# A change to a kernel

A Trainium2 kernel in Tile. Each change is traced through the code before it is run; then its result is given, and at the end why.

## The inputs

From the reference program:

~~~python
D_MODEL = 1024
BATCH = 1
SEQ = 256
DEPTH = 2
D_FF = 2816
FFN_RES_SCALE = 0.5
RMS_EPS = 1e-6
PLE_DIM = 256
QBLK = 128
A_HEADS = 8
A_KV_HEADS = 2
A_GROUP = A_HEADS // A_KV_HEADS
A_HEAD_DIM = 64
WINDOW = 128
B_HEADS = 8
B_Q_LORA = 256
B_KV_LORA = 128
B_NOPE_DIM = 64
B_ROPE_DIM = 32
B_V_DIM = 64
ROPE_THETA = 10000.0
C_HEADS = 16
C_HEAD_DIM = 64
FORGET_BIAS_CENTER = 3.0
N_EVEN = (DEPTH + 1) // 2
N_ODD = DEPTH // 2
EVEN_IN_SPLITS = (A_HEADS * A_HEAD_DIM, A_KV_HEADS * A_HEAD_DIM, A_KV_HEADS * A_HEAD_DIM, B_Q_LORA, B_KV_LORA, B_ROPE_DIM)
EVEN_IN_DIM = A_HEADS * A_HEAD_DIM + 2 * A_KV_HEADS * A_HEAD_DIM + B_Q_LORA + B_KV_LORA + B_ROPE_DIM
EVEN_MIX_DIM = A_HEADS * A_HEAD_DIM + B_HEADS * B_V_DIM
ODD_MIX_DIM = C_HEADS * C_HEAD_DIM
ODD_IN_DIM = 3 * ODD_MIX_DIM + C_HEADS
DEPTH_2 = 1
N_MEM = 256
EPS = 1e-6
NEG = -1e30
MOBA_HEADS = 8
MOBA_HD = 64
MOBA_WIDTH = MOBA_HEADS * MOBA_HD
MOBA_BLOCK = 256
MOBA_TOPK = 3
Q_CHUNK = 128
GMLP_GROUPS = 8
def setup_inputs(seed=0):
    out = dict(first_inputs(seed))
    for name, value in second_inputs(seed + 1).items():
        if name != "x":
            out[name + "_2"] = value
    return out
def setup_inputs(seed=0):
    import zlib
    import numpy as np
    out = dict(_drawn_inputs(seed))
    spreads = {}
    factors = {'ple_norm': 2.811,
     'ev_sinks': 3.7,
     'ev_cq_norm': 4.412,
     'ev_ckv_norm': 3.123,
     'norm_mix_g_2': 4.866,
     'gmlp_norm_g_2': 8.0,
     'norm_xa_g_2': 8.0,
     'norm_mem_g_2': 8.0,
     'norm_ffn_g_2': 30.88,
     'final_g_2': 31.968}
    for name, (base, spread) in spreads.items():
        noise = np.random.default_rng([zlib.crc32(name.encode()), seed]).standard_normal(out[name].shape)
        drawn = base * np.exp(spread * noise) if base else spread * noise
        out[name] = __import__('jax').numpy.asarray(drawn.astype(out[name].dtype))
    for name, factor in factors.items():
        out[name] = (out[name] * factor).astype(out[name].dtype)
    return out
~~~

## The kernel

This version passes the check below. Parts that the changes do not touch are left out, as marked.

~~~python
import numpy as np
import concourse.bass as bass
import concourse.tile as tile
from concourse import mybir
F = mybir.dt.float32
R = mybir.dt.float32r
I32 = mybir.dt.int32
U32 = mybir.dt.uint32
I16 = mybir.dt.int16
B16 = mybir.dt.bfloat16
H16 = mybir.dt.float16
AF = mybir.ActivationFunctionType
OP = mybir.AluOpType
AX = mybir.AxisListType
D = 1024
# ... lines 16 to 18 left out
EPS = 1e-6
# ... lines 20 to 50 left out
def close(units):
    out, wait = [], 0.0
    for u in units:
        if u.fn is None:
# ... lines 55 to 64 left out
class Body:
# ... lines 66 to 68 left out
    def sb(self, shape, dt, tag, bufs=1):
        return self.pool.tile(shape, dt, name=tag, tag=tag, bufs=bufs)
    def slot(self, tag, bufs, n, dt=F):
        return self.sb([128, n], dt, tag, bufs)
    def short(self, dt=F):
        return self.slot("s", 10, 512, dt)
    def ps(self, shape, tag):
        bufs = 2 if tag[0] == "a" else 1
        full = self.psum.tile([128, 512], F, name=tag, tag=tag, bufs=bufs)
        n = int(np.prod(shape[1:]))
        v = full[:shape[0], :n]
        if len(shape) == 3:
            v = v.rearrange("p (a b) -> p a b", a=shape[1])
        elif len(shape) == 4:
            v = v.rearrange("p (a b c) -> p a b c", a=shape[1], b=shape[2])
        return v
    def defer(self, fn, wait=0.0):
        self.pending.append((self.end + wait, fn))
    def mm3(self, out, xh, xl, wh, wl, start, stop):
        t = self.nc.tensor
        t.matmul(out, xh, wh, start=start, stop=False)
        t.matmul(out, xh, wl, start=False, stop=False)
        t.matmul(out, xl, wh, start=False, stop=stop)
    def lin(self, t, key, nk, cols, getx, tag, done, group=None):
        w = sum(c[1] for c in cols)
        per = group or max(1, PIECE // w)
        st = {}
        for k0 in range(0, nk, per):
            ks = list(range(k0, min(nk, k0 + per)))
            def fn(wv, ks=ks):
                if ks[0] == 0:
                    st["ps"] = self.ps([128, w], tag)
                for (wh, wl), k in zip(wv, ks):
                    xh, xl = getx(k)
                    self.mm3(st["ps"], xh, xl, wh, wl, k == 0, k == nk - 1)
                if ks[-1] == nk - 1:
                    self.defer(lambda: done(st["ps"]))
            yield Unit(fn, 3 * w * len(ks) / 2380.0, [(key, k, tuple(cols)) for k in ks])
    def lin2(self, t, key, nk, getx, tags, done, last_split=True):
        st = {}
        n = nk - 2 if last_split else nk
        for k in range(n):
            def fn(wv, k=k):
                if k == 0:
                    st[0], st[1] = self.ps([128, 512], tags[0]), self.ps([128, 512], tags[1])
                xh, xl = getx(k)
                for hf in range(2):
                    self.mm3(st[hf], xh, xl, wv[hf][0], wv[hf][1], k == 0, k == nk - 1)
                if k == nk - 1:
                    self.defer(lambda: (done(0, st[0]), done(1, st[1])))
            yield Unit(fn, 1.28, [(key, k, ((0, 512),)), (key, k, ((512, 512),))])
        if not last_split:
            return
        for hf in range(2):
            def fn(wv, hf=hf):
                if nk == 2:
                    st[hf] = self.ps([128, 512], tags[hf])
                for i, k in enumerate((nk - 2, nk - 1)):
                    xh, xl = getx(k)
# ... lines 128 to 158 stand in the diff
        for j in range(n):
            nc.tensor.transpose(tp[:, j, :], src[:, 128 * j:128 * j + 128], self.ident)
        if gain is None:
            if scale is None:
                nc.scalar.activation(dh, tp, AF.Copy)
                nc.vector.tensor_tensor(dl, tp, dh.bitcast(F), op=OP.subtract)
            else:
                nc.scalar.activation(dh, tp, AF.Copy, scale=scale)
                nc.vector.scalar_tensor_tensor(dl, tp, scale, dh.bitcast(F), op0=OP.mult, op1=OP.subtract)
        else:
            for j in range(n):
                nc.scalar.activation(dh[:, j, :], tp[:, j, :], AF.Copy, scale=gain[:, j:j + 1])
            for j in range(n):
                nc.vector.scalar_tensor_tensor(dl[:, j, :], tp[:, j, :], gain[:, j:j + 1],
                                               dh[:, j, :].bitcast(F), op0=OP.mult, op1=OP.subtract)
    def prime(self, fn):
        x = self.sb([128, 1], F, "prime")
# ... lines 176 to 189 stand in the diff
            def run(_):
                gains = self.gfin if name == "fin" else self.gcols
                s = self.h[t] if src is None else src(t)
                self.split_T(s[:, 512 * hf:512 * hf + 512], 4, self.xH[t][:, 4 * hf:4 * hf + 4, :],
                             self.xL[t][:, 4 * hf:4 * hf + 4, :], f"{tags[hf]}{t}",
# ... lines 195 to 203 stand in the diff
                self.prime(fn)
        if name in EARLY:
            yield Unit(part(0), 0.43, back=[(2, SOON[0]), (1, SOON[1])])
            yield Unit(part(1), 0.43, back=[(2, SOON[2])])
        else:
            yield gap(pre)
            yield Unit(part(0), 0.43)
            yield Unit(part(1), 0.43)
        yield Unit(stats, 0.0)
        yield gap(post)
    def ffn(self, t, key, normname):
        nc = self.nc
        yield from self.norm(t, normname, fn=None if key == "ffa0" else AF.Silu)
        act = {}
        aT = {}
        acc = {}
        def gu(c):
            def done(ps):
                w = self.short()
                sg = w[:, :256]
                nc.scalar.activation(sg, ps[:, :256], AF.Silu, scale=self.rs[t])
                act[c] = w[:, 256:512]
                nc.vector.scalar_tensor_tensor(act[c], ps[:, 256:], self.rs[t], sg, op0=OP.mult, op1=OP.mult)
            return list(self.lin(t, key + "gu", 8, [(256 * c, 256), (FF + 256 * c, 256)], self.getx(t), f"m{t}", done))
        def tr(c):
            w = cut(self.short(R), 128)
            aT[c] = w[:, :2], w[:, 2:]
            self.split_T(act.pop(c), 2, *aT[c], f"p{t}")
        def dn(c):
            last = c == NCH - 1
            for i in range(2):
                def fn(wv, i=i):
                    if c == 0 and i == 0:
                        acc[0], acc[1] = self.ps([128, 512], f"a{t}"), self.ps([128, 512], f"a{t}")
                    h, l = aT[c]
                    for j in range(2):
                        k, hf = (j, i) if last else (i, j)
                        self.mm3(acc[hf], h[:, k, :], l[:, k, :], wv[j][0], wv[j][1],
                                 c == 0 and k == 0, last and k == 1)
                    if last:
                        hs = self.h[t][:, 512 * i:512 * i + 512]
                        nc.vector.scalar_tensor_tensor(hs, acc[i], 0.5, hs, op0=OP.mult, op1=OP.add)
                if last:
                    b = [(key + "dn", 2 * c + j, ((512 * i, 512),)) for j in range(2)]
                else:
                    b = [(key + "dn", 2 * c + i, ((512 * j, 512),)) for j in range(2)]
                yield Unit(fn, 1.28, b)
        for c in range(NCH):
            us = gu(c)
            if c > 0:
# ... lines 254 to 272 left out
    def ple(self, t, i):
# ... lines 274 to 284 left out
        ns = list(self.norm(t, f"ple_norm{i}", tags="mp", half=True))
        yield ns[0]
        yield from self.lin2(t, f"plep{i}", 2, lambda k: (pp["H"][:, k, :], pp["L"][:, k, :]),
                             (f"a{t}", f"a{t}"), pdone)
        yield from ns[1:]
        def gdone(hf):
            def done(ps):
                th = self.sb([128, 512], F, "rope", 2)
                nc.scalar.activation(th, ps, AF.Tanh, scale=self.hr[t])
                nc.vector.scalar_tensor_tensor(th, th, 1.0, pp[hf], op0=OP.add, op1=OP.mult)
                hs = self.h[t][:, 512 * hf:512 * hf + 512]
                nc.vector.scalar_tensor_tensor(hs, th, 0.5, hs, op0=OP.mult, op1=OP.add)
            return done
        for hf in range(2):
            yield from self.lin(t, f"pleg{i}", 8, [(512 * hf, 512)], self.getx(t), f"{'mp'[hf]}{t}", gdone(hf))
    def attn(self, t, nh, nk, qk, v, hd, out, scale, mask, sink=None, cq=None, tags=("p", "m")):
# ... lines 301 to 306 left out
        def scores(g):
            def fn(_):
                s = [cut(self.short(), K) for _ in range(nk)]
                sm = self.sb([128, 6, 4], F, "sm", 4)
                mx, neg, den = sm[:, 0], sm[:, 1], sm[:, 2]
                for b in range(0, 4, hb):
# ... lines 313 to 317 left out
                    for j in range(b, b + hb):
                        m, o, i = mask(4 * g + j), s[j // hb][:, j % hb, :], ps[:, j - b, :]
                        if m is None:
                            m = self.mask[:, :128].unsqueeze(1).to_broadcast([128, nk, 128])
                            o, i = cut(o, 128), cut(i, 128)
                        nc.vector.tensor_tensor_reduce(
                            out=o, in0=i, in1=m, op0=OP.add, op1=OP.max, scale=scale, scalar=-3e38,
                            accum_out=mx[:, j:j + 1])
                    k = slice(b, b + hb)
                    if sink is not None:
                        nc.vector.tensor_tensor(mx[:, k], mx[:, k], sink(g)[:, k], op=OP.max)
                    if cq is not None:
                        nc.vector.tensor_tensor(sm[:, 3, k], mx[:, k], cq(g)[:, k], op=OP.add)
# ... lines 331 to 333 left out
                if sink is not None:
# ... lines 335 to 337 left out
        def exps(g, b):
            def fn(_):
                s, sm = st[g]
                neg, den = sm[:, 1], sm[:, 2]
                for j in range(b, b + hb):
                    e = s[j // hb][:, j % hb, :]
                    nc.scalar.activation(e, e, AF.Exp, bias=neg[:, j:j + 1], accum_out=den[:, j:j + 1])
                if sink is not None and b + hb == 4:
                    nc.scalar.activation(sm[:, 4], sm[:, 3], AF.Exp)
                    nc.gpsimd.tensor_tensor(den, den, sm[:, 4], op=OP.add)
# ... lines 348 to 356 left out
        def trans(g):
            def fn(_):
                s, _ = st[g]
                pT = []
                for i, b in enumerate(range(0, 4, hb)):
# ... lines 362 to 365 left out
                    p = self.sb([128, 512], F, "pTs", 4).rearrange("p (a b c) -> p a b c", a=hb, b=nk)
# ... lines 367 to 402 left out
            yield [W[g]]
            yield [T[g]]
            yield [P[g]]
    def outT(self, t, c0=0):
        return lambda c, n: (self.xH[t][:, c0 + c:c0 + c + n, :], self.xL[t][:, c0 + c:c0 + c + n, :])
    def rope(self, src, dst, t, cs, nh, half, eng):
        nc = self.nc
        s4 = src.rearrange("p n (u f) -> p n u f", u=2)
        d4 = dst.rearrange("p n (u f) -> p n u f", u=2)
        tmp = self.sb([128, 512], F, "rope", 2)
        t4 = tmp[:, :nh * 2 * half].rearrange("p (n u f) -> p n u f", n=nh, u=2)
        cb = cs[:, 0].unsqueeze(1).to_broadcast([128, nh, half])
        sb = cs[:, 1].unsqueeze(1).to_broadcast([128, nh, half])
        for u in range(2):
            eng.tensor_tensor(t4[:, :, u, :], s4[:, :, 1 - u, :], sb, op=OP.mult)
            nc.vector.tensor_tensor(d4[:, :, u, :], s4[:, :, u, :], cb, op=OP.mult)
        nc.vector.tensor_tensor(d4[:, :, 0, :], d4[:, :, 0, :], t4[:, :, 0, :], op=OP.subtract)
        nc.vector.tensor_tensor(d4[:, :, 1, :], d4[:, :, 1, :], t4[:, :, 1, :], op=OP.add)
    def heads_T(self, src, w, n, dst, tag):
        nc = self.nc
        tp = self.ps([128, n, 128], tag)
        for j in range(n):
            nc.tensor.transpose(tp[:w, j, :], src[:, j, :], self.ident)
        nc.scalar.activation(dst, tp[:w], AF.Copy)
    def residual(self, t):
        def done(hf, ps):
            hs = self.h[t][:, 512 * hf:512 * hf + 512]
            self.nc.vector.tensor_tensor(hs, ps, hs, op=OP.add)
        return done
    def even(self, t):
        nc = self.nc
        yield from self.norm(t, "mix_norm0")
        V = self.ev.setdefault(t, {})
        def e1(ps):
            V["kt"] = self.slot("KT", 2, 2048)
            V["vs"] = self.slot("V", 2, 1024)
            V["ex"] = self.slot("E", 2, 1024)
            V["c1"] = self.slot("C1", 2, 1040)
            V["c2"] = self.slot("C2", 2, 1040)
            V["kcatT"] = cut(V["kt"][:, :1024], 128)
            V["v"] = V["kt"][:, 1024:1536]
            V["akT"] = cut(V["kt"][:, 1536:1664], 128)
            V["av"] = V["kt"][:, 1664:1792]
            V["aqT"] = cut(V["vs"][:, :512], 128)
            V["e0"] = V["vs"][:, 512:928]
            V["aq"], V["qr"], V["ak"] = V["ex"][:, :512], V["ex"][:, 512:768], V["ex"][:, 768:896]
            V["qcat"], V["kcat"] = cut(V["c1"][:, :768], 96), cut(V["c2"][:, :768], 96)
            nc.scalar.activation(V["ak"], ps[:, :128], AF.Copy, scale=self.rs[t])
            nc.scalar.activation(V["av"], ps[:, 128:], AF.Copy, scale=self.rs[t])
# ... lines 452 to 461 stand in the diff
            nc.vector.tensor_copy(V["kcat"][:, :, 64:], kr.to_broadcast([128, 8, 32]))
        def e2(ps):
            nc.scalar.activation(V["aq"], ps, AF.Copy, scale=self.rs[t])
        def lora_T(_):
            V["lH"], V["lL"] = (cut(self.short(R)[:, :384], 128) for _ in range(2))
            self.split_T(V["e0"], 3, V["lH"], V["lL"], f"p{t}", gain=self.gcols[:, 96:99])
        def akT(_):
            self.heads_T(V["ak"].unsqueeze(1), 128, 1, V["akT"], f"a{t}")
        def uq0(ps):
            nc.scalar.activation(V["qcat"][:, :, :64], ps.rearrange("p (h d) -> p h d", h=8), AF.Copy, scale=V["rq"])
        def uq1(ps):
            qr = V["qr"]
            nc.scalar.activation(qr, ps, AF.Copy, scale=V["rq"])
            self.rope(qr.rearrange("p (h d) -> p h d", h=8), V["qcat"][:, :, 64:], t, self.csB[t], 8, 16, nc.vector)
        def aqT(_):
            self.heads_T(V["aq"].rearrange("p (n w) -> p n w", n=4), 128, 4, V["aqT"], f"p{t}")
        def kv(hf, ps):
            if hf == 0:
                nc.scalar.activation(V["kcat"][:, :, :64], ps.rearrange("p (h d) -> p h d", h=8), AF.Copy,
                                     scale=V["rkv"])
            else:
                nc.scalar.activation(V["v"], ps, AF.Copy, scale=V["rkv"])
        def aqk(h):
            g, j = divmod(h, 4)
            q = V["aqT"][64 * g:64 * g + 64, j, :]
            return q, [self.ev[c]["akT"][64 * g:64 * g + 64, 0, :] for c in range(t + 1)]
        a = list(self.attn(
            t, 8, t + 1, aqk, lambda h: [self.ev[c]["av"][:, 64 * (h // 4):64 * (h // 4) + 64] for c in range(t + 1)],
            64, self.outT(t), 0.125,
            mask=lambda h: self.alibi[:, h, 128 * (1 - t):], sink=lambda g: self.sinks[:, 4 * g:4 * g + 4],
            tags=("p", "a")))
        def catT(nm, hf):
            def fn(_):
                if nm == "qcat":
                    V["qcatT", hf] = cut(self.short(), 128)
                    d = V["qcatT", hf]
                else:
                    d = V["kcatT"][:, 4 * hf:4 * hf + 4, :]
                self.heads_T(V[nm][:, 4 * hf:4 * hf + 4, :], 96, 4, d[:96], f"{'pm'[nm == 'kcat']}{t}")
            return Unit(fn, 0.5)
        b = list(self.attn(
            t, 8, t + 1, lambda h: (V["qcatT", h // 4][:96, h % 4, :],
                                    [self.ev[c]["kcatT"][:96, h, :] for c in range(t + 1)]),
            lambda h: [self.ev[c]["v"][:, 64 * h:64 * h + 64] for c in range(t + 1)],
            64, self.outT(t, 4), 96.0 ** -0.5, mask=lambda h: self.mask[:, 128 * (1 - t):]))
        x = self.getx(t)
        def lx(k):
            return V["lH"][:, k], V["lL"][:, k]
        u1, u2, u0 = (list(self.lin(t, "ev_in", 8, [c], x, f"{tag}{t}", done)) for c, tag, done in
                      (((416, 256), "p", e1), ((672, 512), "m", e2), ((0, 416), "m", e0)))
# ... lines 512 to 519 left out
        cT = {(nm, hf): catT(nm, hf) for nm in ("qcat", "kcat") for hf in range(2)}
        cT["qcat", 0].deps.append((uq[1], 2.2))
        cT["kcat", 0].deps.append((ukv[0], 1.0))
        for hf in range(2):
# ... lines 524 to 531 left out
    def sb_later(self, V, key, shape, tag, bufs):
        def get():
            if key not in V:
                V[key] = self.sb(shape, F, tag, bufs)
            return V[key]
        return get
    def odd(self, t):
        nc = self.nc
        yield from self.norm(t, "mix_norm1")
        V = self.od.setdefault(t, {})
        def fdone(ps):
            w = self.sb([128, 5, 16], F, "fw")
            nc.vector.scalar_tensor_tensor(w[:, 0], ps, self.rs[t], self.bf, op0=OP.mult, op1=OP.add)
            nc.vector.scalar_tensor_tensor(w[:, 1], w[:, 0], -1.0, w[:, 0], op0=OP.mult, op1=OP.max)
            nc.scalar.activation(w[:, 2], w[:, 1], AF.Exp, scale=-1.0)
            nc.scalar.activation(w[:, 3], w[:, 2], AF.Ln, bias=1.0)
            V["lf"] = self.sb([128, 16], F, "lf", 2)
# ... lines 549 to 551 left out
        def cat(nm, hf, w):
            def done(ps):
                if hf == 0:
                    V[nm] = cut(self.slot("C1" if nm == "q" else "C2", 2, 1040), 65)
                    if nm == "q":
                        nc.gpsimd.memset(V[nm][:, :, 64:], -8.0)
                nc.scalar.activation(V[nm][:, 8 * hf:8 * hf + 8, :64], ps.rearrange("p (h d) -> p h d", h=8), AF.Copy,
                                     scale=self.rs[t])
            return done
        def vdone(hf):
            def done(ps):
                if hf == 0:
                    V["v"] = self.slot("V", 2, 1024)
                nc.scalar.activation(V["v"][:, 512 * hf:512 * hf + 512], ps, AF.Copy, scale=self.rs[t])
            return done
        def cum(_):
# ... lines 568 to 573 left out
            V["c"] = self.sb([128, 16], F, "fc", 2)
            nc.vector.tensor_copy(V["c"], ps)
            nc.vector.tensor_copy(V["k"][:, :, 64:], V["c"].unsqueeze(2))
        def catT(nm, g):
            def fn(_):
                if nm == "q":
                    V["qT", g] = cut(self.slot("qT", 4, 512), 128)
                    d = V["qT", g]
                else:
                    if g == 0:
                        V["kT"] = cut(self.slot("KT", 2, 2048), 128)
                    d = V["kT"][:, 4 * g:4 * g + 4, :]
                self.heads_T(V[nm][:, 4 * g:4 * g + 4, :], 65, 4, d[:65], f"p{t}")
            return Unit(fn, 0.5)
        def outs(c, n):
            if c >= 4:
                return self.xH[t][:, c:c + n, :], self.xL[t][:, c:c + n, :]
            if c == 0:
                w = cut(self.slot("ao", 2, 1024, R), 128)
                V["oH"], V["oL"] = w[:, :4], w[:, 4:]
            return V["oH"][:, c:c + n, :], V["oL"][:, c:c + n, :]
        def ox(k):
            return (V["oH"][:, k], V["oL"][:, k]) if k < 4 else (self.xH[t][:, k, :], self.xL[t][:, k, :])
        x = self.getx(t)
        k0, k1, q0, q1, v0, v1 = (list(self.lin(t, "od_in", 8, [(c, 512)], x, f"m{t}", done)) for c, done in
                                  ((1024, cat("k", 0, 65)), (1536, cat("k", 1, 65)), (0, cat("q", 0, 65)),
                                   (512, cat("q", 1, 65)), (2048, vdone(0)), (2560, vdone(1))))
        b = list(self.attn(
            t, 16, t + 1, lambda h: (V["qT", h // 4][:65, h % 4, :],
                                     [self.od[c]["kT"][:65, h, :] for c in range(t + 1)]),
            lambda h: [self.od[c]["v"][:, 64 * h:64 * h + 64] for c in range(t + 1)],
            64, outs, 0.125, mask=lambda h: self.mask[:, 128 * (1 - t):],
            cq=lambda g: V["c"][:, 4 * g:4 * g + 4], tags=("p", "a")))
        S0, S1, W0, T0, P0, S2, W1, T1, P1, S3, W2, T2, P2, W3, T3, P3 = b
        kT, qT = ([catT(nm, g) for g in range(4)] for nm in "kq")
        for g, S in enumerate((S0, S1, S2, S3)):
            S[0].deps += [(kT[g], 1.0), (qT[g], 1.0)]
        yield from k0
        yield Unit(cum, 0.1)
        yield from [*q0[:2], kT[0], *q0[2:], kT[1], *k1[:2], qT[0], k1[2], *S0, k1[3], qT[1], q1[0], *S1, *q1[1:3], kT[2], q1[3],
                    kT[3], v0[0], qT[2], *W0, v0[1], *S2, *v0[2:], *W1, v1[0], *T0, v1[1], *P0, v1[2], *T1, v1[3], *P1, qT[3],
                    *S3, *W2, *T2, *P2, *W3, *T3, *P3]
        yield gap(0.6)
        yield from self.lin2(t, "od_out", 8, ox, (f"a{t}", f"a{t}"), self.residual(t))
    def memkv(self, t):
        nc = self.nc
        V = self.xa.setdefault(t, {})
        gi = GAINS.index("norm_mem_g_2") * 8
        def load(_):
            V["mem"] = self.slot("C2", 2, 1040)[:, :1024]
            w = self.slot("C1", 2, 1040)
            V["kT"], V["v"] = cut(w[:, :512], 128), w[:, 512:1024]
# ... lines 626 to 634 stand in the diff
                             gain=self.gcols[:, gi + 4 * hf:gi + 4 * hf + 4])
            return fn
        def kdone(ps):
            V["kn"] = cut(self.sb([128, 512], F, "rope", 2), 128)
            nc.scalar.activation(V["kn"].rearrange("p a b -> p (a b)"), ps, AF.Copy, scale=V["rm"])
        def vdone(ps):
            nc.scalar.activation(V["v"], ps, AF.Copy, scale=V["rm"])
        def kT(_):
            self.heads_T(V["kn"], 128, 4, V["kT"], f"p{t}")
        def x(k):
            return tuple(m[:, k % 4, :] for m in V["m"][k // 4])
        return ([Unit(load, 0.0)], [Unit(stats, 0.0)], [Unit(half(0), 0.5), Unit(half(1), 0.5)],
                list(self.lin(t, "xa_kv", 8, [(0, 512)], x, f"m{t}", kdone)), Unit(kT, 0.5),
                list(self.lin(t, "xa_kv", 8, [(512, 512)], x, f"m{t}", vdone)))
    def fin1(self, t):
        nc = self.nc
        fin_g = {}
        def load(_):
# ... lines 653 to 666 stand in the diff
            nc.vector.tensor_scalar(self.h[t], self.h[t], fin_g["r"], None, op0=OP.mult)
        ns = list(self.norm(t, "fin"))
        return [Unit(load, 0.0)] + ns[:3] + [Unit(stats, 0.0)] + ns[4:], [Unit(scale, 0.0), self.mark(t, "fin1")]
    def mix2(self, t):
        nc = self.nc
        V = self.m2.setdefault(t, {})
        ns, late = self.fin1(t)
        yield from ns
        x = self.getx(t)
        def qk(nm):
            def done(ps):
                if nm == "k":
                    V["c1"], V["c2"] = self.slot("C1", 2, 1040), self.slot("C2", 2, 1040)
                    V["kt"], V["vs"] = self.slot("KT", 2, 2048), self.slot("V", 2, 1024)
                    V["ex"] = self.slot("E", 2, 1024)
                    V["kT"], V["v"], V["ga"] = cut(V["kt"][:, :512], 128), V["kt"][:, 512:1024], V["kt"][:, 1024:]
                    V["gb"], V["v_"], V["u"] = V["vs"], V["ex"][:, :512], V["ex"][:, 512:]
                    V["qT"] = cut(self.slot("qT", 4, 512), 128)
                w = V["c1" if nm == "q" else "c2"]
                raw = w[:, :512]
                nc.scalar.activation(raw, ps, AF.Copy, scale=self.rs[t])
                V[nm] = w[:, 512:1024]
                self.rope(raw.rearrange("p (h d) -> p h d", h=8), V[nm].rearrange("p (h d) -> p h d", h=8), t,
                          self.csM[t], 8, 32, nc.vector)
            return done
        def qkT(nm):
            def fn(_):
                self.heads_T(V[nm].rearrange("p (n w) -> p n w", n=4), 128, 4, V[nm + "T"], f"p{t}")
            return Unit(fn, 0.5)
        def vdone(ps):
            nc.scalar.activation(V["v"], ps, AF.Copy, scale=self.rs[t])
        def gelu(nm):
# ... lines 699 to 707 stand in the diff
        yield from late
        yield from ks[2:]
        yield from self.lin(t, "in2", 8, [(0, 512)], x, f"m{t}", qk("q"))
        def outs(c, n):
            if "oH" not in V:
                w = cut(self.slot("ao", 2, 1024, R), 128)
                V["oH"], V["oL"] = w[:, :4], w[:, 4:]
            return V["oH"][:, c:c + n], V["oL"][:, c:c + n]
        def mqk(h):
            o, j = divmod(h, 4)
            return V["qT"][64 * o:64 * o + 64, j, :], [self.m2[c]["kT"][64 * o:64 * o + 64, j, :] for c in range(t + 1)]
        a = list(self.attn(
            t, 8, t + 1, mqk, lambda h: [self.m2[c]["v"][:, 64 * h:64 * h + 64] for c in range(t + 1)],
            64, outs, 0.125, mask=lambda h: self.mask[:, 128 * (1 - t):], tags=("p", "a")))
        def sgu(_):
            ps = self.ps([128, 8, 64], f"a{t}")
            for g in range(8):
                nc.tensor.matmul(ps[:, g, :], self.wsT[:, g, :], V["v_"][:, 64 * g:64 * g + 64], start=True, stop=True)
            y = V["u"].rearrange("p (g d) -> p g d", g=8)
            z = cut(self.sb([128, 512], F, "rope", 2), 64)
            nc.vector.tensor_tensor(z, ps, self.bs.unsqueeze(2).to_broadcast([128, 8, 64]), op=OP.add)
            nc.vector.tensor_tensor(y, z, y, op=OP.mult)
        def gT(_):
            w = cut(self.slot("E", 2, 1024, R), 128)
            V["gH"], V["gL"] = w[:, :4], w[:, 4:]
            self.split_T(V["u"], 4, V["gH"], V["gL"], f"p{t}")
        def gate(nm, hf):
            def done(ps):
                nc.scalar.activation(V[nm][:, 512 * hf:512 * hf + 512], ps, AF.Tanh, scale=self.hr[t])
            return done
        def vnorm(_):
            nc.vector.scalar_tensor_tensor(V["v_"], V["v_"], V["rg"], self.gm_g, op0=OP.mult, op1=OP.mult)
        g = []
        for c0, dn in ((2048, gelu("v_")), (1536, gelu("u")), (1024, vdone), (2560, gate("ga", 0)), (3072, gate("ga", 1)),
                       (3584, gate("gb", 0)), (4096, gate("gb", 1))):
            g += list(self.lin(t, "in2", 8, [(c0, 512)], x, f"m{t}", dn))
        yield g[0]
        yield qkT("k")
        yield g[1]
        yield qkT("q")
        yield from g[2:7]
        yield Unit(vnorm, 0.0)
        yield from g[7:10]
        rest = g[10:]
        order = [a[0], 1, a[1], 1, a[2], 1, a[3], 2, a[4], 1, a[5], 1, a[6], 2, a[7], 3, [Unit(sgu, 0.86)], 3,
                 [Unit(gT, 0.43)]]
        for o in order:
            if isinstance(o, list):
                yield from o
# ... lines 757 to 760 left out
        def branch(nm):
            def done(hf, ps):
                gs = V[nm][:, 512 * hf:512 * hf + 512]
                nc.vector.scalar_tensor_tensor(gs, gs, 1.0, ps, op0=OP.add, op1=OP.mult)
                if nm == "gb":
                    ga = V["ga"][:, 512 * hf:512 * hf + 512]
                    nc.vector.tensor_tensor(ga, ga, gs, op=OP.add)
# ... lines 768 to 773 left out
        def fin(hf):
            def fn(_):
                self.split_T(V["ga"][:, 512 * hf:512 * hf + 512], 4, self.xH[t][:, 4 * hf:4 * hf + 4, :],
                             self.xL[t][:, 4 * hf:4 * hf + 4, :], f"{'pm'[hf]}{t}", scale=0.5)
# ... lines 778 to 789 left out
    def cross(self, t, mk, kT, mv):
        nc = self.nc
        V = self.xa[t]
        ns = list(self.norm(t, "norm_xa_g_2"))
        yield from mk
        yield from ns[1:4]
        def qdone(ps):
            w = self.slot("E", 2, 1024)
            V["q"], V["qT"] = cut(w[:, :512], 128), cut(w[:, 512:], 128)
            nc.scalar.activation(V["q"].rearrange("p a b -> p (a b)"), ps, AF.Copy, scale=self.rs[t])
# ... lines 800 to 896 left out
    def load_piece(self, p):
        n = len(self.pieces)
        if p < n:
            w, off = self.widths[p], self.offs[p]
            src = self.ap["ws"][off:off + 128 * w].rearrange("(p w) -> p w", w=w)
        else:
            w = PIECE
            kind, j = self.items[p - n]
            src = self.ap["wdn"][j] if kind == "D" else self.ap["wup"][:, j, :]
        raw = self.sb([128, PIECE], F, "raw", NRAW)[:, :w]
        self.nc.sync.dma_start(raw, src)
        self.raw[p] = raw
    def split(self, p):
# ... lines 910 to 913 left out
        src = self.raw.pop(p)
        w = src.shape[-1]
        h, l = (self.slot(f"w{x}{self.slots[p]}", 1, PIECE, R)[:, :w] for x in "HL")
        nc.scalar.activation(h, src, AF.Copy)
        d = w - self.share
        nc.vector.tensor_tensor(l[:, :d], src[:, :d], h[:, :d].bitcast(F), op=OP.subtract)
        if self.share:
            nc.gpsimd.tensor_tensor(l[:, d:], src[:, d:], h[:, d:].bitcast(F), op=OP.subtract)
# ... lines 922 to 926 left out
    def run_units(self, units):
# ... lines 928 to 931 left out
        for t in range(2):
            n, last = [0] * (len(units[t]) + 1), len(self.pieces)
            n[-1] = last
            for i in range(len(units[t]) - 1, -1, -1):
                if units[t][i].piece is not None:
# ... lines 937 to 948 left out
        def start(t):
# ... lines 950 to 953 left out
            if u.piece is not None:
# ... lines 955 to 971 left out
        while pos[0] < len(units[0]) or pos[1] < len(units[1]):
# ... lines 973 to 980 left out
            if u.piece is not None:
# ... lines 982 to 998 left out
    def peer_q(self, t):
        nc = self.nc
        V = self.pe.setdefault(t, {})
        gi = GAINS.index("norm_ffn_g_2") * 8
        def xn(_):
            V["xn"] = [self.short() for _ in range(2)]
            for hf in range(2):
                nc.gpsimd.tensor_scalar(V["xn"][hf], self.h[t][:, 512 * hf:512 * hf + 512], self.rs[t], None,
# ... lines 1007 to 1013 left out
        def qdone(c):
            def done(ps):
                V["q", c] = cut(self.slot("qT", 4, 512), 128)
                nc.scalar.activation(V["q", c], cut(ps, 128), AF.Copy, scale=self.rs[t])
# ... lines 1018 to 1077 left out
    def peer_sel(self, t):
        nc = self.nc
        V = self.pe[t]
        def cand(_):
# ... lines 1082 to 1089 left out
            for a in range(8):
                n = PAIRS[a]
                for eng, d, x in ((nc.vector, V["c"], v), (nc.gpsimd, V["e"], f)):
                    eng.tensor_tensor(d[:, :, o:o + n], x[:, :, 1, :n],
                                      x[:, :, 0, a:a + 1].to_broadcast([128, 8, n]), op=OP.add)
                o += n
            for eng, d, x in ((nc.vector, V["c"], v), (nc.gpsimd, V["e"], f)):
                eng.tensor_tensor(d[:, :, o:], x[:, :, 0, 8:], x[:, :, 1, 0:1].to_broadcast([128, 8, 8]), op=OP.add)
            w = self.slot("V", 2, 1024)
            names = ["tv", "tp", "tf", "ex", "es", "ei", "i1"]
            for i, nm in enumerate(names):
                V[nm] = w[:, 128 * i:128 * i + 128]
# ... lines 1102 to 1130 left out
        def fin(_):
            ei, i1 = V["ei"].bitcast(I32), V["i1"].bitcast(I32)
# ... lines 1133 to 1141 left out
        def finT(_):
            ps = self.ps([128, 3, 128], f"p{t}")
            for j, nm in enumerate(("tf", "es", "ex")):
                nc.tensor.transpose(ps[:, j, :], V[nm], self.ident)
# ... lines 1146 to 1224 left out
        nc.vector.tensor_tensor(l, ca, h.bitcast(F), op=OP.subtract)
        self.ca[j] = h, l
    def experts(self):
# ... lines 1228 to 1258 left out
                    u.end = max(x for x, c in zip(free, u.cost) if c)
                    us.pop(0).fn(None)
                    moved = True
        for m, (kind, j) in enumerate(self.items):
            self.share = SHARE if any(bg) else 0
            if m == DAHEAD - 1:
                now = 1e6
                while any(bg):
                    now += 20.0
                    background(now)
                for i in range(2):
                    self.prep(i)
            if kind == "U":
                if j == 0:
                    y = {(t, hf): self.ps([128, 512], f"a{t}") for t in range(2) for hf in range(2)}
                if j + 2 < 128:
                    self.prep(j + 2)
                if j == 100:
                    self.fin_g = self.slot("E", 2, 1024)
                    self.row(self.fin_g, "final_g_2", 1024)
            self.prefetch(n0 + m, n0 + m)
            wh, wl = self.hl.pop(n0 + m)
            if kind == "D":
                if j % 2 == 0:
                    if not room:
                        tag, bufs, n = ring[nring % len(ring)]
                        w = cut(self.slot(tag, bufs, n)[:, :n // 512 * 512], 512)
                        room = [w[:, i] for i in range(n // 512)]
                        nring += 1
                    pair = room.pop(0)
                    self.act[j], self.act[j + 1] = pair[:, :256], pair[:, 256:]
                    ps = self.ps([128, 2, 256], f"m{j // 2 % 2}")
                for k in range(8):
                    c = slice(128 * k, 128 * k + 128)
                    xh, xl = (x[:, k].rearrange("p a b -> p (a b)") for x in (self.xjH, self.xjL))
                    nc.tensor.matmul(ps[:, j % 2, :], wh[:, c], xh, start=k == 0, stop=False)
                    nc.tensor.matmul(ps[:, j % 2, :], wh[:, c], xl, start=False, stop=False)
                    nc.tensor.matmul(ps[:, j % 2, :], wl[:, c], xh, start=False, stop=k == 7)
            else:
                held[j] = self.ca.pop(j), wh, wl
                def up(t, j, hf):
                    (ch, cl), wh, wl = held[j]
                    c, d = slice(128 * t, 128 * t + 128), slice(512 * hf, 512 * hf + 512)
                    self.mm3(y[t, hf], ch[:, c], cl[:, c], wh[:, d], wl[:, d], j == 0, j == 127)
                for t in range(2 if j < 128 - NP else 1):
                    for hf in range(2):
                        up(t, j, hf)
                if j < 128 - NP:
                    held.pop(j)
# ... lines 1308 to 1320 stand in the diff
                nc.scalar.activation(cut(pair, 256), ps, AF.Gelu_apprx_tanh)
            if any(bg):
                background(2.6 * (m + 1))
                filled = m
            elif 0 not in self.cb and m >= filled + 3:
                self.load_coef(0)
    def finish(self, t, hf, y):
        nc = self.nc
        if hf == 0:
            self.fin[t] = self.slot("ao", 2, 1024), self.sb([128, 2], F, "ss2", 2), self.sb([128, 1], F, "rf", 2)
        w, ss, _ = self.fin[t]
# ... lines 1332 to 1345 stand in the diff
        for hf in range(2):
            c = slice(512 * hf, 512 * hf + 512)
            if t == 1 and hf == 0:
                nc.vector.tensor_scalar(w[:, c], w[:, c], r, None, op0=OP.mult)
            else:
                nc.scalar.activation(w[:, c], w[:, c], AF.Copy, scale=r)
            nc.sync.dma_start(self.ap["out"][128 * t:128 * t + 128, c], w[:, c])
    def constants(self):
        nc, ap = self.nc, self.ap
        def load(name, shape, src=None, bufs=1):
            x = self.sb(shape, F, "c_" + name, bufs)
            nc.sync.dma_start(x, ap[name] if src is None else src)
            return x
        def bc(name, n):
            a = ap[name]
            return load(name, [128, n], bass.AP(tensor=a.tensor, offset=a.offset, ap=[[0, 128], [1, n]]))
        self.ident = load("ident", [128, 128])
        self.gcols = load("gcols", [128, 107])
        self.prime(AF.Silu)
        self.h = {}
        for t in range(2):
            self.h[t] = self.sb([128, 1024], F, f"h{t}")
            for hf in range(2):
                c = slice(512 * hf, 512 * hf + 512)
                nc.sync.dma_start(self.h[t][:, c], ap["x"][128 * t:128 * t + 128, c])
            self.load_piece(t)
        self.next_load = 2
        self.load, self.bc = load, bc
        self.share = 0
        self.xjH, self.xjL = (self.sb([128, 8, 2, 128], R, n) for n in ("xH", "xL"))
        for t in range(2):
            self.xH[t], self.xL[t] = self.xjH[:, :, t, :], self.xjL[:, :, t, :]
    def late_constants(self):
        load, bc, ap = self.load, self.bc, self.ap
        self.mask = load("mask", [128, 256])
        self.alibi = self.slot("stage", 1, 2048).rearrange("p (a b) -> p a b", a=8)
        self.nc.sync.dma_start(self.alibi, ap["alibi"])
        self.csB = [self.sb([128, 2, 16], F, f"csB{t}") for t in range(2)]
        self.csM = [self.sb([128, 2, 32], F, f"csM{t}") for t in range(2)]
        for t in range(2):
            self.nc.sync.dma_start(self.csB[t], ap["csB"][t])
            self.nc.sync.dma_start(self.csM[t], ap["csM"][t])
        self.sinks = bc("ev_sinks", 8)
        self.bf = bc("od_b_f", 16)
        self.triu = load("triu", [128, 128])
        self.iota = load("iota", [128, 128])
        self.bs = load("bsT", [128, 8])
        self.gfin = self.sb([128, 8], F, "gfin")
        gi = GAINS.index("norm_mix_g_2") * 8
# ... lines 1395 to 1408 left out
    def build(self, units, experts=True):
        tc = self.tc
        self.xH, self.xL, self.rs, self.hr, self.pp = {}, {}, {}, {}, {}
        self.raw, self.hl, self.next_load, self.next_split = {}, {}, 0, 0
        with tc.tile_pool(name="sb", bufs=1) as self.pool, \
# ... lines 1414 to 1485 left out
def kernel(**inputs):
# ... lines 1487 to 1490 left out
    with tile.TileContext(nc) as tc:
# ... lines 1492 to 1497 left out
        for n, a in arrays.items():
            ap[n[3:-5]] = nc.dram_tensor(n, a.shape, F, kind="ExternalInput").ap()
# ... lines 1500 to 1503 left out
~~~

## The check

Each version is built for the chip and then run in the instruction-level simulator with its race detector on. The run must end, and the outputs must be finite and agree with the reference within bounds. A version can fail by a data race, a semaphore race, a deadlock, NaN or inf, wrong values, a read of memory that it has not written, or a refusal by the build. The simulator fills memory that was never written with NaN and refuses most reads of bytes that still belong to an earlier tile. Tile gives a tile its slot at its first write; tiles of one tag take their slots in the order in which the code first writes them, while other ready work may be reordered; a deadlock over slots is found when the kernel is built.

## Change 1, to the kernel above

~~~diff
--- before.py
+++ after.py
@@ -128,31 +128,20 @@
                     self.mm3(st[hf], xh, xl, wv[i][0], wv[i][1], k == 0, k == nk - 1)
                 self.defer(lambda: done(hf, st[hf]))
             yield Unit(fn, 1.28, [(key, nk - 2, ((512 * hf, 512),)), (key, nk - 1, ((512 * hf, 512),))])
-    def rsqrt(self, ss, n, out, g=None):
-        g = g or self.nc.gpsimd
+    def rsqrt(self, ms, out, other=None):
+        v = self.nc.vector
         w = self.sb([128, 4], F, "rsq", 3)
-        g.tensor_scalar(w[:, 0:1], ss, 1.0 / n, EPS, op0=OP.mult, op1=OP.add)
-        g.tensor_scalar(w[:, 2:3].bitcast(I32), w[:, 0:1].bitcast(I32), -0.5, float(0x5F3759DF),
+        m, y, z = w[:, 0:1], w[:, 1:2], w[:, 2:3]
+        if other is None:
+            v.tensor_scalar(m, ms, EPS, -0.5, op0=OP.add, op1=OP.mult)
+        else:
+            v.tensor_scalar(z, other, EPS, EPS, op0=OP.add, op1=OP.mult)
+            v.tensor_scalar(m, ms, z, -0.5, op0=OP.add, op1=OP.mult)
+        v.tensor_scalar(y.bitcast(I32), m.bitcast(I32), -0.5, float(0x5F3759DF - 2 ** 30 - 2 ** 22),
                         op0=OP.mult, op1=OP.add)
-        g.tensor_scalar(w[:, 1:2], w[:, 0:1], -0.5, None, op0=OP.mult)
-        y = w[:, 2:3]
         for i in range(3):
-            g.tensor_scalar(w[:, 3:4], y, y, w[:, 1:2], op0=OP.mult, op1=OP.mult)
-            z = out if i == 2 else w[:, 2:3]
-            g.tensor_scalar(z, w[:, 3:4], 1.5, y, op0=OP.add, op1=OP.mult)
-    def rsqrt2(self, ss, ns, out):
-        g = self.nc.gpsimd
-        w = self.sb([128, 8], F, "rsq2", 2)
-        v, xh, u = w[:, 0:2], w[:, 2:4], w[:, 4:6]
-        for i in range(2):
-            g.tensor_scalar(v[:, i:i + 1], ss[:, i:i + 1], 1.0 / ns[i], EPS, op0=OP.mult, op1=OP.add)
-        g.tensor_scalar(out.bitcast(I32), v.bitcast(I32), -0.5, float(0x5F3759DF), op0=OP.mult, op1=OP.add)
-        g.tensor_scalar(xh, v, -0.5, None, op0=OP.mult)
-        for i in range(3):
-            g.tensor_tensor(u, out, out, op=OP.mult)
-            g.tensor_tensor(u, u, xh, op=OP.mult)
-            g.tensor_scalar(u, u, 1.5, None, op0=OP.add)
-            g.tensor_tensor(out, out, u, op=OP.mult)
+            v.tensor_scalar(z, y, y, m, op0=OP.mult, op1=OP.mult)
+            v.tensor_scalar(out if i == 2 else y, z, 1.5, y, op0=OP.add, op1=OP.mult)
     def split_T(self, src, n, dh, dl, tag, gain=None, scale=None):
         nc = self.nc
         tp = self.ps([128, n, 128], tag)
@@ -176,14 +165,14 @@
         self.nc.scalar.activation(x, self.ident[:, :1], fn)
     def getx(self, t):
         return lambda k: (self.xH[t][:, k, :], self.xL[t][:, k, :])
-    def sumsq(self, src, n, ss=None):
+    def meansq(self, src, n, ss=None, of=None):
         ss = self.sb([128, 1], F, "ss", 4) if ss is None else ss
         self.nc.scalar.activation(self.slot("junk", 1, 512).bitcast(mybir.dt.bfloat16)[:, :n], src, AF.Square,
-                                  accum_out=ss)
+                                  scale=(of or n) ** -0.5, accum_out=ss)
         return ss
     def half_rs(self, t):
         self.hr[t] = self.sb([128, 1], F, "hrs", 2)
-        self.nc.gpsimd.tensor_scalar(self.hr[t], self.rs[t], 0.5, None, op0=OP.mult)
+        self.nc.vector.tensor_scalar(self.hr[t], self.rs[t], 0.5, None, op0=OP.mult)
     def norm(self, t, name, src=None, rname="rs", pre=PRE, post=POST, tags="pa", fn=None, half=False):
         gi = 0 if name == "fin" else GAINS.index(name) * 8
         def part(hf):
@@ -195,9 +184,9 @@
                              gain=gains[:, gi + 4 * hf:gi + 4 * hf + 4])
             return run
         def stats(_):
-            ss = self.sumsq(self.h[t] if src is None else src(t), 1024)
+            ss = self.meansq(self.h[t] if src is None else src(t), 1024)
             self.rs[t] = self.sb([128, 1], F, f"{rname}{t}", 2)
-            self.rsqrt(ss, 1024, self.rs[t])
+            self.rsqrt(ss, self.rs[t])
             if half:
                 self.half_rs(t)
             if fn is not None and t == 0:
@@ -452,10 +441,11 @@
         def e0(ps):
             nc.scalar.activation(V["e0"], ps, AF.Copy, scale=self.rs[t])
             ss = self.sb([128, 2], F, "ss2", 2)
-            self.sumsq(V["e0"][:, :256], 256, ss[:, 0:1])
-            self.sumsq(V["e0"][:, 256:384], 128, ss[:, 1:2])
+            self.meansq(V["e0"][:, :256], 256, ss[:, 0:1])
+            self.meansq(V["e0"][:, 256:384], 128, ss[:, 1:2])
             r = self.sb([128, 2], F, "rqkv", 2)
-            self.rsqrt2(ss, (256, 128), r)
+            for i in range(2):
+                self.rsqrt(ss[:, i:i + 1], r[:, i:i + 1])
             V["rq"], V["rkv"] = r[:, 0:1], r[:, 1:2]
             kr = V["vs"][:, 928:960].unsqueeze(1)
             self.rope(V["e0"][:, 384:416].unsqueeze(1), kr, t, self.csB[t], 1, 16, nc.vector)
@@ -626,9 +616,9 @@
             nc.sync.dma_start(V["mem"], self.ap["mem_2"][128 * t:128 * t + 128, :])
         def stats(_):
             V["m"] = [[cut(self.short(R), 128) for _ in range(2)] for _ in range(2)]
-            ss = self.sumsq(V["mem"], 1024)
+            ss = self.meansq(V["mem"], 1024)
             V["rm"] = self.sb([128, 1], F, "rm", 2)
-            self.rsqrt(ss, 1024, V["rm"])
+            self.rsqrt(ss, V["rm"])
         def half(hf):
             def fn(_):
                 self.split_T(V["mem"][:, 512 * hf:512 * hf + 512], 4, *V["m"][hf], f"{'pm'[hf]}{t}",
@@ -653,14 +643,13 @@
             fin_g[0] = self.slot("E", 2, 1024)
             self.row(fin_g[0], "final_norm", 1024)
         def stats(_):
-            r, q = self.sb([128, 1], F, "rf", 2), self.sb([128, 1], F, "rg", 2)
-            self.rsqrt(self.sumsq(self.h[t], 1024), 1024, r)
+            r = self.sb([128, 1], F, "rf", 2)
+            first = self.meansq(self.h[t], 1024)
             nc.vector.tensor_tensor(self.h[t], self.h[t], fin_g[0], op=OP.mult)
-            ss = self.sumsq(self.h[t], 1024)
+            second = self.meansq(self.h[t], 1024)
             self.rs[t] = self.sb([128, 1], F, f"rs{t}", 2)
-            nc.gpsimd.tensor_scalar(ss, ss, r, r, op0=OP.mult, op1=OP.mult)
-            self.rsqrt(ss, 1024, q)
-            nc.gpsimd.tensor_tensor(self.rs[t], q, r, op=OP.mult)
+            self.rsqrt(second, self.rs[t], first)
+            self.rsqrt(first, r)
             self.half_rs(t)
             fin_g["r"] = r
         def scale(_):
@@ -699,9 +688,9 @@
             def done(ps):
                 nc.scalar.activation(V[nm], ps, AF.Gelu_apprx_tanh, scale=self.rs[t])
                 if nm == "v_":
-                    ss = self.sumsq(V[nm], 512)
+                    ss = self.meansq(V[nm], 512)
                     V["rg"] = self.sb([128, 1], F, "rg", 2)
-                    self.rsqrt(ss, 512, V["rg"])
+                    self.rsqrt(ss, V["rg"])
             return done
         ks = list(self.lin(t, "in2", 8, [(512, 512)], x, f"m{t}", qk("k")))
         yield from ks[:2]
@@ -1308,13 +1297,13 @@
                 if j == 127:
                     for hf in range(2):
                         self.finish(0, hf, y)
-                    self.finish_r(0, nc.gpsimd)
+                    self.finish_r(0)
                     for hf in range(2):
                         for i in range(128 - NP, 128):
                             up(1, i, hf)
                         self.finish(1, hf, y)
                     self.finish_out(0)
-                    self.finish_r(1, nc.vector)
+                    self.finish_r(1)
                     self.finish_out(1)
             self.prefetch(n0 + m + AHEAD, n0 + m + 1)
             if kind == "D" and j % 2 == 1:
@@ -1332,14 +1321,14 @@
         c = slice(512 * hf, 512 * hf + 512)
         h = self.h[t][:, c]
         nc.vector.tensor_tensor(h, y[t, hf], h, op=OP.add)
-        self.sumsq(h, 512, ss[:, hf:hf + 1])
+        self.meansq(h, 512, ss[:, hf:hf + 1], 1024)
         nc.gpsimd.tensor_tensor(w[:, c], h, self.fin_g[:, c], op=OP.mult)
         if hf == 1:
             self.on_mark(t, "peer")
-    def finish_r(self, t, eng):
+    def finish_r(self, t):
         w, ss, r = self.fin[t]
-        eng.tensor_tensor(ss[:, 0:1], ss[:, 0:1], ss[:, 1:2], op=OP.add)
-        self.rsqrt(ss[:, 0:1], 1024, r, eng)
+        self.nc.vector.tensor_tensor(ss[:, 0:1], ss[:, 0:1], ss[:, 1:2], op=OP.add)
+        self.rsqrt(ss[:, 0:1], r)
     def finish_out(self, t):
         nc = self.nc
         w, _, r = self.fin[t]
~~~

### Trace

1. The hunks in order.
 - `rsqrt`/`rsqrt2`: a single routine, all on VectorE, taking a mean square. Tag `rsq` keeps [128,4] and 3 bufs; tag `rsq2` goes.
 - `sumsq` becomes `meansq`: the Square ACTIVATE gains `scale=(of or n) ** -0.5`. `half_rs` moves from GpSimd to VectorE.
 - `norm.stats`: new calls, same tags `ss`, `rs{t}`.
 - `e0`: two `meansq` into the `ss2` columns, then two `rsqrt` calls into the `rqkv` columns.
 - `memkv.stats`: new calls, tags `ss`, `rm`.
 - `fin1.stats`: `first`, `second`, a new three-argument `rsqrt`; the tag `rg` tile is no longer made here.
 - `gelu`: new calls, tag `rg`.
 - `experts` and `finish_r`: the engine argument is dropped.
 - `finish`: `meansq(h, 512, ss[:, hf:hf + 1], 1024)`.
 No PSUM bank and no explicit semaphore is touched.

2. Seed of `rsqrt`. `v.tensor_scalar(m, ms, EPS, -0.5, op0=OP.add, op1=OP.mult)` makes m = -(ms+EPS)/2, a negative float. Does the bit trick survive the sign? Let B be the bits of v = ms+EPS. Halving subtracts 2^23, and the sign bit read as int32 subtracts 2^31, so the integer is B - 2^23 - 2^31. Times -0.5 gives -B/2 + 2^22 + 2^30. The added constant `0x5F3759DF - 2 ** 30 - 2 ** 22` cancels both, leaving 0x5F3759DF - B/2, the old seed.
 Trial with v = 1: B = 0x3F800000 = 1065353216; m is -0.5, integer -1090519040; half, negated, is 545259520. The constant is 1597463007 - 1073741824 - 4194304 = 519526879. The sum is 1064786399, just below 1065353216, a float near 0.966. The seed is right.

3. Does fp32 arithmetic on these integers spoil it? The Trainium skill's VectorE page says integer operands are converted to FP32 and are exact only below 2^24. The integer's magnitude stays under 2^31, so one rounding moves it by at most 64; the other roundings are of the same order or smaller. Against a 2^23 mantissa that is a relative change near 1e-5 in the seed, far below the seed's own error of a few percent. The sum is about 1e9, so it fits int32. Closed.

4. Newton trips. i = 0: `v.tensor_scalar(z, y, y, m, op0=OP.mult, op1=OP.mult)` gives z = y²·m = -0.5·v·y²; the next line gives (z + 1.5)·y into `y`. For v = 1, y = 0.966: z = -0.4666, y = 0.9983. i = 1: z = -0.4983, y about 0.999996. i = 2 writes `out`, about 1 to fp32 precision. The old code used `w[:, 1:2]` = -0.5·v in the same place, so the recurrence is unchanged.

5. Operands and ordering within `w`. `m`, `y`, `z` are columns 0, 1, 2, each written before it is read: m, then y from m, then z from y. With `other`, z is first written by `v.tensor_scalar(z, other, EPS, EPS, ...)`, read as a pointer scalar for m, and rewritten in the loop. Column 3 is neither written nor read. Is `out=y` with pointer scalar `y` a hazard? The input stream is z, one element per partition, and that element's result needs the scalar before it can be stored, so no later element can see the new y. The two pointer scalars `y` and `m` are both fp32, as the skill requires of a pair. All start at partition 0.
 Back-to-back VectorE dependences are not made safe by queue order; the skill's DRAIN warning says a [P,1] scalar can be read stale. Here Tile tracks RAW, WAR and WAW on tiles and emits the waits, and `bitcast` is a view of the same tile. Closed.

6. `meansq`. ACTIVATE applies the scale before the function, so Square yields x²/n, and the accumulator sums fp32 results: the mean. n = 1024 gives scale 0.03125; 256 gives 0.0625; 128 and 512 give inexact but fp32-accurate scales. The junk view is 512 fp32 = 1024 bf16, enough for `[:, :n]` at n = 1024. Only the discarded output is bf16; `ss` is fp32. In `finish`, n = 512 with `of` = 1024 makes each half a share of the 1024 mean, and `finish_r` adds the halves: sum/1024 as before.

7. `e0`. Columns 0 and 1 of `ss` get the means over 256 and 128. The loop writes `r[:, 0:1]` and `r[:, 1:2]`, exactly the columns that `V["rq"], V["rkv"]` name. Each call takes one `rsq` tile of 3; nothing keeps `w` after the call returns.

8. `fin1`. Does the merged formula equal the old one? Old: r = (first+E)^-½, q = (second·r² + E)^-½, result q·r. Squaring and inverting: (second·r² + E)/r² = second + E·(first+E). New: z = (first + EPS)·EPS, m = -0.5·(second + z). Equal. The argument order `self.rsqrt(second, self.rs[t], first)` matches `(ms, out, other)`. Old `ss` was a sum multiplied by r² and divided by 1024; here means replace both sums consistently.
 `first` is read from `self.h[t]` before the gain multiply writes it; that WAR edge is tracked. `second` reads after it. `r` is written by `self.rsqrt(first, r)` and stored in `fin_g["r"]`, which only the later `scale` unit reads. `half_rs` follows the `rs` write.

9. Slots. `ss` has 4 bufs; `first` and `second` use two per t, as the two `sumsq` calls did, and `first` now lives until the second `rsqrt`. Could that wedge? `first`'s last reader needs only an `rsq` slot and `rf`. Between the creation of `first` and its release the code takes `ss` for `second`, `rs{t}` and two `rsq` tiles in turn, besides `junk` in each `meansq`; two live `ss` tiles sit within four. The `rsq` tiles free as each chain ends, and `rf` keeps its old count. `rg` loses its `fin1` tile, leaving `gelu`'s. No cycle appears.

10. VectorE load. Could a chain moved from GpSimd block something it waits on? `finish_r(0)` needs `ss` from ScalarE squares of `h`, which follow the VectorE adds of `finish(0, hf, y)` already earlier in code order. The matmuls of `up(1, i, hf)` do not feed it. `finish_out(0)` reads `r` afterwards. No backward edge.

11. Names. The printed callers `norm`, `e0`, `memkv`, `fin1`, `gelu`, `finish`, `finish_r` all use the new signatures. Left-out lines could hold another caller of `sumsq` or `rsqrt2`; those lines are not printed, so nothing is claimed about them. `finish_r(self, t)` is called with one argument in both places.

12. Weighing. No fault was found in arithmetic, ordering, slots or operand legality. The riskiest new access is the int32 view of a negative `m`, closed by the constant `0x5F3759DF - 2 ** 30 - 2 ** 22`; next is the `other` path, closed by the algebra of step 8. The forecast is a pass, with residual risk in slot scheduling and unprinted callers.

Verdict before the run: it passes the check (chance of passing: 93 in 100).

### Result

The version passed the check. It also gave the right result on a Trainium2 chip.

## Why change 1 passed

A near version produced NaN or inf:

~~~text
NonfiniteError: rsq_9306 has 1 nonfinite elements, 0.78125%
~~~

From that version to this one:

~~~diff
--- before.py
+++ after.py
@@ -129,13 +129,18 @@
                 self.defer(lambda: done(hf, st[hf]))
             yield Unit(fn, 1.28, [(key, nk - 2, ((512 * hf, 512),)), (key, nk - 1, ((512 * hf, 512),))])
-    def rsqrt(self, ms, out):
+    def rsqrt(self, ms, out, other=None):
         v = self.nc.vector
-        n = ms.shape[-1]
         w = self.sb([128, 4], F, "rsq", 3)
-        y, z = w[:, :n], w[:, 2:2 + n]
-        v.tensor_scalar(y, ms, EPS, -0.5, op0=OP.add, op1=OP.mult)
-        v.scalar_tensor_tensor(z, ms, EPS, y, op0=OP.add, op1=OP.mult)
-        v.scalar_tensor_tensor(z, z, -0.5, y, op0=OP.mult, op1=OP.mult)
-        v.scalar_tensor_tensor(out, z, 1.5, y, op0=OP.add, op1=OP.mult)
+        m, y, z = w[:, 0:1], w[:, 1:2], w[:, 2:3]
+        if other is None:
+            v.tensor_scalar(m, ms, EPS, -0.5, op0=OP.add, op1=OP.mult)
+        else:
+            v.tensor_scalar(z, other, EPS, EPS, op0=OP.add, op1=OP.mult)
+            v.tensor_scalar(m, ms, z, -0.5, op0=OP.add, op1=OP.mult)
+        v.tensor_scalar(y.bitcast(I32), m.bitcast(I32), -0.5, float(0x5F3759DF - 2 ** 30 - 2 ** 22),
+                        op0=OP.mult, op1=OP.add)
+        for i in range(3):
+            v.tensor_scalar(z, y, y, m, op0=OP.mult, op1=OP.mult)
+            v.tensor_scalar(out if i == 2 else y, z, 1.5, y, op0=OP.add, op1=OP.mult)
     def split_T(self, src, n, dh, dl, tag, gain=None, scale=None):
         nc = self.nc
@@ -440,5 +445,6 @@
             self.meansq(V["e0"][:, 256:384], 128, ss[:, 1:2])
             r = self.sb([128, 2], F, "rqkv", 2)
-            self.rsqrt(ss, r)
+            for i in range(2):
+                self.rsqrt(ss[:, i:i + 1], r[:, i:i + 1])
             V["rq"], V["rkv"] = r[:, 0:1], r[:, 1:2]
             kr = V["vs"][:, 928:960].unsqueeze(1)
@@ -638,12 +644,11 @@
             self.row(fin_g[0], "final_norm", 1024)
         def stats(_):
-            r, q = self.sb([128, 1], F, "rf", 2), self.sb([128, 1], F, "rg", 2)
-            self.rsqrt(self.meansq(self.h[t], 1024), r)
+            r = self.sb([128, 1], F, "rf", 2)
+            first = self.meansq(self.h[t], 1024)
             nc.vector.tensor_tensor(self.h[t], self.h[t], fin_g[0], op=OP.mult)
-            ss = self.meansq(self.h[t], 1024)
+            second = self.meansq(self.h[t], 1024)
             self.rs[t] = self.sb([128, 1], F, f"rs{t}", 2)
-            nc.vector.tensor_scalar(ss, ss, r, r, op0=OP.mult, op1=OP.mult)
-            self.rsqrt(ss, q)
-            nc.vector.tensor_tensor(self.rs[t], q, r, op=OP.mult)
+            self.rsqrt(second, self.rs[t], first)
+            self.rsqrt(first, r)
             self.half_rs(t)
             fin_g["r"] = r
~~~

The change could most easily have broken in the seed of `rsqrt`, because `m` is now negative when its bits are read as an integer. The line `float(0x5F3759DF - 2 ** 30 - 2 ** 22)` removes what the sign bit and the halving add, so `y` starts within a few percent of the inverse root. Three trips of `z = y*y*m`, `(z + 1.5)*y` then converge. The merged norm in `fin1` is algebraically the old one.

The near version had no bit seed and no loop. With v = ms + EPS it set `y` to -v/2, then `z` to -v²/2, then to -v³/8, and wrote (1.5 - v³/8)·(-v/2) to `out`. That is a polynomial, not an inverse root: it is negative for small v, and for large v it rises as v⁴/16 where the root falls. The message names an `rsq` tile with 1 bad element; 0.78125% is 1 of 128, a one-column read. Likely the wrong scales fed later norms until such a column overflowed; which call and line did so is not named. The deciding rule comes from the code: a few trips of the step reach the root only from a seed near it. The version also gave the right result on the chip.

The trace in hindsight. The forecast was right. Step 2 decided it, with step 4 for convergence: for v = 1 the seed integer recounts to 1064786399, about 0.966, and the trips give 0.9983 and 0.999996. Step 8's algebra also recounts: second + EPS·(first + EPS). Step 5 argued from the data flow, without a cited rule, that writing `y` while it is a pointer scalar is safe; the pass in the simulator and on the chip settles that use. Step 11 left callers of `sumsq` and `rsqrt2` in unprinted lines open; the pass shows none broke the run. Step 9's slot doubt is settled by the build.

To carry over. When a bit-trick inverse square root is rewritten to seed from a negated, halved value, recompute the integer constant for that sign and exponent and run one value through the seed and the Newton trips. Newton steps without a seed near the root are a polynomial that can grow without bound.
